# A change to a kernel

A Trainium2 kernel in raw Bass. Each change is traced through the code before it is run; then its result is given, and at the end why.

## The inputs

From the reference program:

~~~python
D_MODEL = 1024
BATCH = 1
SEQ = 256
DEPTH = 2
CHUNK = 64
Q_BLOCK = 128
ROPE_THETA = 500000.0
NORM_EPS = 1e-6
N_MIXERS = 2
DA_HEADS = 8
DA_HEAD_DIM = D_MODEL // (2 * DA_HEADS)
DA_ROT = DA_HEAD_DIM // 4
MLA_HEADS = 16
MLA_Q_RANK = 384
MLA_KV_RANK = 256
MLA_NOPE = 64
MLA_ROPE = 32
MLA_V = 64
FFN_HIDDEN = 2816
CONV_WIDTH = 3
N_DA_LAYERS = (DEPTH + N_MIXERS - 1) // N_MIXERS
N_MLA_LAYERS = DEPTH // N_MIXERS
N_CONV_LAYERS = (DEPTH + N_MIXERS - 1) // N_MIXERS
N_ATTN_LAYERS = DEPTH // N_MIXERS
N_HEADS = 16
N_KV_HEADS = 4
HEAD_DIM = D_MODEL // N_HEADS
GROUP = N_HEADS // N_KV_HEADS
WINDOW = 128
BLOCK = 128
NEG_INF = -1e30
N_BUCKETS = 32
MAX_DISTANCE = 128
PEER_HEADS = 8
N_KEYS = 128
N_EXPERTS = N_KEYS * N_KEYS
PEER_TOPK = 16
QUERY_DIM = 256
SUB_DIM = QUERY_DIM // 2
PEER_CHUNK = 128
RMS_EPS = 1e-6
_drawn_inputs = setup_inputs
def setup_inputs(seed=0):
    out = dict(first_inputs(seed))
    for name, value in second_inputs(seed + 1).items():
        if name != "x":
            out[name + "_2"] = value
    return out
def setup_inputs(seed=0):
    import zlib
    import numpy as np
    out = dict(_drawn_inputs(seed))
    spreads = {}
    factors = {'attn_norm_g': 2.85,
     'ffn_norm_g': 4.421,
     'da_subln_g': 4.836,
     'mla_q_norm_g': 8.0,
     'mla_kv_norm_g': 8.0,
     'ffn_conv_b': 4.578,
     'final_norm_g': 4.127,
     'attn_norm_g_2': 8.0,
     'attn_sink_2': 8.0,
     'rel_bias_2': 8.0,
     'ffn_norm_g_2': 8.0,
     'peer_w_q_2': 3.814,
     'peer_subkeys_2': 3.816,
     'peer_u_2': 4.225,
     'peer_v_2': 3.794,
     'final_norm_g_2': 2.879}
    for name, (base, spread) in spreads.items():
        noise = np.random.default_rng([zlib.crc32(name.encode()), seed]).standard_normal(out[name].shape)
        drawn = base * np.exp(spread * noise) if base else spread * noise
        out[name] = __import__('jax').numpy.asarray(drawn.astype(out[name].dtype))
    for name, factor in factors.items():
        out[name] = (out[name] * factor).astype(out[name].dtype)
    return out
~~~

## The kernel

This version passes the check below. Parts that the changes do not touch are left out, as marked.

~~~python
from contextlib import ExitStack
import numpy as np
import concourse.bass as bass
from concourse import mybir
ALU = mybir.AluOpType
ACT = mybir.ActivationFunctionType
AX = mybir.AxisListType
F32 = mybir.dt.float32
F32R = mybir.dt.float32r
U32 = mybir.dt.uint32
P = 128
T = 256
# ... lines 13 to 28 left out
BLK = 1024
# ... lines 30 to 85 left out
def program(nc, I, consts, hot, laid_columns, laid_rows, out):
# ... lines 87 to 127 left out
        B = plan[f"peer{layer}"][0]
        return B + i if i < LEAD else B + 2 * i - 1
    def v_block(layer, i):
        B = plan[f"peer{layer}"][0] + LEAD
# ... lines 132 to 134 left out
    with ExitStack() as ctx:
# ... lines 136 to 148 left out
        raw = sb("raw", [P, RING, BLK])
        hi_at = here[0]
        hi = sb("hi", [P, RING, BLK], F32R)
        lo_at = here[0]
        lo = sb("lo", [P, RING, BLK], F32R)
# ... lines 154 to 159 left out
        early = sb("early", [P, RING, BLK], F32, offset=hi_at)
# ... lines 161 to 171 left out
        PS = ctx.enter_context(nc.psum_tensor("PS", [P, 8, 512], F32))
# ... lines 173 to 200 left out
        def S(name):
            if name not in sems:
                sems[name] = ctx.enter_context(nc.semaphore(name))
            return sems[name]
# ... lines 205 to 247 left out
        da.S, da.PT = view(12288, 16, 384), view(18432, 4, 384)
# ... lines 249 to 265 left out
        mla.S, mla.PT = view(17728, 16, 384), view(23872, 8, 384)
# ... lines 267 to 284 left out
        gqa.S, gqa.PT = view(7168, 16, 512), view(23552, 4, 512)
# ... lines 286 to 350 left out
        def _(pe):
# ... lines 352 to 459 left out
            def turn(name, src):
                base, kcs = xt[name]
                for j in range((kcs + 1) // 2):
                    ks = [k for k in (2 * j, 2 * j + 1) if k < kcs]
                    b = aux((name, j), [(xt_lo, base + ks[-1] + 1)])
# ... lines 465 to 469 left out
            def norm(name):
                base, kcs = xt[name]
                b = [aux((name, j), [(xt_lo, base + 2 * j + 2)]) for j in range(4)]
# ... lines 473 to 486 left out
                fresh[0] = base
# ... lines 488 to 716 left out
            def ffn(layer, nm):
                norm(nm)
                B, G0 = plan[f"up{layer}"]
                done = S("conv_read")
# ... lines 721 to 723 left out
                base = 11 * layer
                g = 2
                with pe.Fori(0, 4, 1) as it:
                    for g in (2, 3):
                        pe.wait_ge(done, base + g - 1 + it * 2)
                        paired_group(B + 4 * g, G0 + g, it * 8)
                pe.wait_ge(done, base + 9)
                paired_group(B + 40, G0 + 10)
                for g in (9, 10):
                    acc_free[G0 + g] = [(done, base + g + 1)]
# ... lines 734 to 781 left out
        def _(act):
            cp = nc.scalar
            def split(B, size=BLK, ex=0):
                s = B % RING
                act.wait_ge(raw_in[s], landed[B] + 4 * ex)
                if B >= RING:
                    act.wait_ge(split_used, B - RING + 1 + ex)
                cp.activation(hi[:, s, 0:size], raw[:, s, 0:size], ACT.Copy).then_inc(hi_made, 1)
            nxt = [0]
            def splits_to(B):
                while nxt[0] < B:
                    split(nxt[0], sizes.get(nxt[0], BLK))
                    nxt[0] += 1
            def turned(name, gain, first=0):
                base, kcs = xt[name]
# ... lines 797 to 879 left out
                        for t in range(TT):
                            cp.activation(da.sq[:, t, h % 4 * a.e:(h % 4 + 1) * a.e], da.O[:, t, h * a.e:(h + 1) * a.e], ACT.Square,
                                          accum_out=sst[:, t * DA_H + h:t * DA_H + h + 1]).then_inc(S("da_sq_made"), 1)
                    if a is gqa and s == a.nsub:
                        act.wait_ge(S("sink_diff"), 1)
                        cp.activation(sink_e, sink_e, ACT.Tanh).then_inc(S("sink_tanh"), 1)
                    if a is gqa and s == a.nsub + 1:
                        act.wait_ge(S("sink_recip"), 1)
                        cp.activation(sink_e, sink_e, ACT.Square, scale=2.0, bias=minus1).then_inc(S("sink_exp"), 1)
                splits_to(plan[f"{nm}_wo"][0] + AHEAD)
                if a is da:
                    act.wait_ge(S("da_ms_made"), 1)
                    cp.activation(rst_root, sst, ACT.Sqrt).then_inc(S("da_rt_made"), 1)
            def after(B):
                act.wait_ge(split_used, B)
            def load(dst, src):
                act.dma_start(dst, src).then_inc(params_in, 16)
            load(con[:, P:], consts[:, P:])
            load(lamv, laid_rows[:, 0:4 * DA_DH].rearrange("o (k d) -> o k d", d=DA_DH).to_broadcast([P, 4, DA_DH]))
            load(sinks, laid_rows[:, 4 * DA_DH:].to_broadcast([P, GQA_H]))
            load(subg, I["da_subln_g"].rearrange("l (p o) -> p (l o)", o=1))
            load(hotv[0:BUCKETS + 1, :], hot[:, 0:512])
            load(relv[0:BUCKETS, :], I["rel_bias_2"])
            load(relv[BUCKETS:BUCKETS + 1, :], hot[BUCKETS:BUCKETS + 1, 512:])
            act.wait_ge(S("columns_in"), 16)
            norm("n0", G_ATTN)
            splits_to(1)
            act.wait_ge(S("rstd_made"), 1)
            B, G0 = plan["da_qkv"]
            def qkv_copy(g, it=0):
                ex = it * 2
                act.wait_ge(split_used, B + 4 * g + 4 + ex * 4)
                src = PS[:, 2 * ((G0 + g) % 2), :]
                if g >= 4:
                    cp.activation(vda[:, 0, 4 * g - 16:4 * g - 12, 0:2 * DA_DH],
                                  src.rearrange("p (h e) -> p h e", e=2 * DA_DH), ACT.Copy,
                                  scale=rstd[:, 0:1]).then_inc(S("copied_act"), 1)
                else:
                    cp.activation(qkv[:, 0, bass.ds(g * 512 + ex * 512, 512)], src, ACT.Copy,
                                  scale=rstd[:, 0:1]).then_inc(S("copied_act"), 1)
            splits_to(4)
            with act.Fori(0, 2, 1) as it:
                for g in (0, 1):
                    for b in range(4):
                        split(B + 4 * (g + 1) + b, BLK, it * 8)
                    qkv_copy(g, it)
            for b in range(4):
                split(B + 20 + b)
            qkv_copy(4)
            qkv_copy(5)
            nxt[0] = B + 24
            act.wait_ge(S("rel_table"), 1)
            act.dma_start(dtab, dsb[0:GQA_H, :]).then_inc(S("table_out"), 16)
            attention(da)
            act.wait_ge(S("table_out"), 16)
            turned("oda", subg)
            splits_to(plan["da_wo"][0] + 8 + 2)
            def ffn(layer, nm, gain):
                norm(nm, gain)
                B, G0 = plan[f"up{layer}"]
                base = 11 * layer
                W = W_FFN + layer * 8 * FT
                def conv_a(g, it=0):
                    act.wait_ge(split_used, B + 4 * g + 4 + it * 8)
                    for n in range(4):
                        col = (2 * g + n if n < 2 else FT + 2 * g + n - 2) + it * 4
                        cp.activation(cbuf[:, g % 2, n, :], PS[:, 2 * ((G0 + g) % 2) + n // 2, (n % 2) * T:(n % 2 + 1) * T],
                                      ACT.Identity, scale=pT[:, bass.ds(W + 4 * FT + col, 1)],
                                      bias=pT[:, bass.ds(W + 6 * FT + col, 1)]).then_inc(S("conv_a"), 1)
                def silu(g, it=0):
                    act.wait_ge(S("conv_made"), 4 * (base + g) + 4 + it * 8)
                    cp.activation(sil[:, g % 2, :], cbuf[:, g % 2, 0:2, :].rearrange("p a b -> p (a b)"),
                                  ACT.Tanh, scale=0.5).then_inc(S("silu_made"), 1)
                def hi_out(g, it=0):
                    act.wait_ge(S("prod_made"), base + g + 1 + it * 2)
                    cp.activation(actH[:, bass.ds(2 * g + it * 4, 2), :].rearrange("p a b -> p (a b)"), prod[:, g % 2, :],
                                  ACT.Copy).then_inc(S("act_hi"), 1)
                def step(g, it=0):
                    split(B + 4 * g + 5, BLK, it * 8)
                    conv_a(g, it)
# ... lines 960 to 974 stand in the diff
            ffn(0, "n1", G_FFN)
            norm("n2", G_ATTN + KD)
            def rows_linear(name, groups, dst, after=(), normed=None):
                B, G0 = plan[name]
                ends = []
                for per, ncol, _ in groups:
                    B += len(per)
                    ends.append(B)
                def one(g):
                    splits_to(ends[g])
                def copy(g):
                    act.wait_ge(split_used, ends[g])
                    o = dst(0, g)
                    ps = PS[:, 2 * ((G0 + g) % 2), 0:groups[g][1]]
                    if normed is None:
                        cp.copy(o, ps).then_inc(S("copied_act"), 1)
                    else:
                        act.wait_ge(S("rstd_made"), 2 * norms[normed][0] + 1)
                        cp.activation(o, ps, ACT.Copy, scale=rstd[:, 0:1]).then_inc(S("copied_act"), 1)
                one(0)
                for g in range(len(groups)):
                    if g + 1 < len(groups):
                        one(g + 1)
                    copy(g)
                    if g in after:
                        after[g]()
            copies = tcopies["mla_in"]
            def squares(x, c0, c1):
                act.wait_ge(S("copied_dve"), copies + x + 1)
                act.wait_ge(S("copied_act"), copies + x + 1)
                for t in range(TT):
                    cp.activation(XS[:, t, c0:c1], proj[:, t, c0:c1], ACT.Square,
                                  accum_out=sst[:, 2 * x + t:2 * x + t + 1]).then_inc(S("mla_sq"), 1)
                act.wait_ge(S("mla_ms"), x + 1)
                cp.activation(sst[:, 4 + 2 * x:6 + 2 * x], sst[:, 2 * x:2 * x + 2], ACT.Sqrt).then_inc(S("mla_rt"), 1)
            def q_part():
                squares(0, 0, MLA_QR)
                splits_to(plan["mla_uq"][0] + 1)
            rows_linear("mla_in", [([2] * 4, 512, 0), ([4, 4], 160, 0)],
                        lambda t, g: proj[:, t, 0:512] if g == 0 else proj[:, t, 512:672], {0: q_part}, "n2")
            turned("mcq", G_MQ)
            splits_to(plan["mla_uq"][0] + 2)
            squares(1, MLA_QR, MLA_QR + MLA_KR)
            splits_to(plan["mla_uq"][0] + AHEAD)
            rows_linear("mla_uq", [([2, 1], 512, 0)] * 3,
                        lambda t, g: arena[:, 1344 + t * 1536 + g * 512:1344 + t * 1536 + (g + 1) * 512],
                        {0: lambda: turned("mck", G_MKV, MLA_QR // P)})
            B, G0 = plan["mla_ukv"]
            splits_to(B + 1)
            for g in range(4):
                if g < 3:
                    splits_to(B + g + 2)
                act.wait_ge(split_used, B + g + 1)
                both = PS[:, 2 * ((G0 + g) % 2), :].rearrange("p (h c d) -> p h c d", h=4, c=2)
                cp.copy(mv[:, 0, 4 * g:4 * g + 4, 0:MLA_V], both[:, :, 1, :]).then_inc(S("mla_v0"), 1)
                cp.copy(mk[:, 0, 4 * g:4 * g + 4, 0:MLA_NOPE], both[:, :, 0, :]).then_inc(S("copied_act"), 1)
            attention(mla)
            turned("omla", None)
            splits_to(plan["mla_wo"][0] + 8 + 2)
            ffn(1, "n3", G_FFN + KD)
            norm("f0")
            norm("n4", G_CONV2)
            B, G0 = plan["cin"]
            splits_to(B + 4)
            for g in range(6):
                if g < 5:
                    splits_to(B + 4 * g + 8)
                if g < 2:
                    act.wait_ge(split_used, B + 4 * g + 4)
                    p = 2 * ((G0 + g) % 2)
                    cp.copy(cvC[:, 4 * g:4 * g + 4, :].rearrange("p (a c) b -> p a (c b)", a=2), PS[:, p:p + 2, :]).then_inc(S("mix_read"), 1)
                elif g < 4:
                    act.wait_ge(S("mix_u"), g - 1)
                    for k in range(4 * (g - 2), 4 * (g - 1)):
                        cp.activation(cvZ[:, k, :], cvU[:, k, :], ACT.Copy,
                                      scale=pT[:, W_CONV2 + KD + k:W_CONV2 + KD + k + 1]).then_inc(S("mix_z"), 1)
                else:
                    act.wait_ge(S("mix_y"), g - 3)
                    k = 4 * (g - 4)
                    cp.copy(actH[:, k:k + 4, :], cvY[:, g - 4, :, :]).then_inc(S("mix_hi"), 1)
# ... lines 1055 to 1101 left out
            def peer(layer):
# ... lines 1103 to 1117 left out
                for p in range(RING):
                    act.wait_ge(S("lead_weighed"), h0 + 4 * p + 4)
                    split(M + p)
                with act.Fori(0, (LEAD - 2) // 4, 1) as it:
                    for p in range(4):
                        lead_high(p + 2, it * 4)
                        split(M + p + RING, BLK, it * 4)
                p0 = LEAD - 2
                with act.Fori(0, (P - LEAD - 2) // 2, 1) as it:
                    for x in range(2):
                        split(M + p0 + RING + 2 * x, BLK, it * 4)
                        gelu(LEAD + x, it * 2)
                        split(M + p0 + RING + 2 * x + 1, BLK, it * 4)
                split(B + 2 * P - 2)
                gelu(P - 2)
                split(B + 2 * P - 1)
# ... lines 1134 to 1158 left out
        def _(dve):
            V = nc.vector
            chain = [0]
            step = S("dve_step")
            def link(ins):
                chain[0] += 1
                ins.then_inc(step, 1)
                dve.wait_ge(step, chain[0])
            def last(instructions):
                for ins in instructions:
                    chain[0] += 1
                    ins.then_inc(step, 1)
                dve.wait_ge(step, chain[0])
            def split(B, size=BLK, ex=0):
                s = B % RING
                dve.wait_ge(hi_made, made(B) + ex)
                V.tensor_tensor(lo[:, s, 0:size], raw[:, s, 0:size], hi[:, s, 0:size].bitcast(F32),
                                ALU.subtract).then_inc(lo_made, 1)
# ... lines 1177 to 1199 left out
            def splits_to(B):
                while nxt[0] < B:
                    split(nxt[0], sizes.get(nxt[0], BLK))
                    nxt[0] += 1
            def turned(name, gain, first=0):
                base, kcs = xt[name]
                for k in range(kcs):
                    b = 4 + (aux_at[(name, k // 2)] - 1) % 4
                    dve.wait_ge(xt_hi, base + min(k - k % 2 + 2, kcs))
# ... lines 1209 to 1350 left out
                    return
                dve.wait_ge(S(f"{nm}_values_made"), a.nsub)
                parts = [sums_in(b) for b in range(5)]
                inv = rden.rearrange("p s t -> p (s t)")
                if a is gqa:
                    dve.wait_ge(S("sink_exp"), 1)
                    last([V.tensor_tensor(den[:, q:q + n], o[:, :, a.e], sink_e[:, q:q + n], ALU.add) for q, n, o in parts])
                    link(V.reciprocal(inv, den))
                else:
                    last([V.reciprocal(inv[:, q:q + n], o[:, :, a.e]) for q, n, o in parts])
                for q, n, o in parts:
                    cuts = [q] + [x for x in (16,) if q < x < q + n] + [q + n]
                    for x0, x1 in zip(cuts, cuts[1:]):
                        i = V.tensor_tensor(oview[:, x0 // 16, x0 % 16:x0 % 16 + x1 - x0, :], o[:, x0 - q:x1 - q, 0:a.e],
                                            inv[:, x0:x1].unsqueeze(2).to_broadcast([P, x1 - x0, a.e]), ALU.mult)
                    i.then_inc(S(f"{nm}_o_read"), 1)
                dve.wait_ge(S(f"{nm}_o_read"), 5)
                V.tensor_copy(rstd[:, 4:5], rstd[:, 0:1]).then_inc(S(f"{nm}_o_made2"), 2)
                splits_to(plan[f"{nm}_wo"][0] + 1)
            link(V.memset(minus1, -1.0))
            V.memset(ss, 1.0).then_inc(S("set_up"), 1)
            mean("n0", 0)
            root("n0", 0)
            dve.wait_ge(S("columns_in"), 16)
            turned("n0", G_ATTN)
            mean("n0", 1)
            splits_to(1)
            root("n0", 1)
            dve.wait_ge(S("rstd_made"), 2)
            B, G0 = plan["da_qkv"]
            def qkv_copy(g, it=0):
                dve.wait_ge(split_used, B + 4 * g + 4 + it * 8)
                src = PS[:, 2 * ((G0 + g) % 2) + 1, :]
                if g >= 4:
                    V.tensor_scalar(vda[:, 1, 4 * g - 16:4 * g - 12, 0:2 * DA_DH],
                                    src.rearrange("p (h e) -> p h e", e=2 * DA_DH), rstd[:, 1:2], None,
                                    ALU.mult).then_inc(S("copied_dve"), 1)
                else:
                    V.tensor_scalar(qkv[:, 1, bass.ds(g * 512 + it * 1024, 512)], src, rstd[:, 1:2], None,
                                    ALU.mult).then_inc(S("copied_dve"), 1)
            splits_to(3)
            dve.wait_ge(params_in, 16 * N_PARAMS)
            link(V.tensor_tensor(lamp, lamv[:, 0:2, :], lamv[:, 2:4, :], ALU.mult))
            link(V.tensor_reduce(lam_sum, lamp, AX.X, ALU.add))
            exp_small(lam_sum, lamt[:, 0:2], lamt[:, 2:4].bitcast(mybir.dt.int32), lamt[:, 4:6], lamt[:, 6:8])
            link(V.tensor_scalar(sinks, sinks, 0.25, None, ALU.mult))
            link(V.tensor_scalar(neg_sinks, sinks, -1.0, None, ALU.mult))
            link(V.tensor_scalar(subg, subg, 1.0 - LAMBDA_INIT, None, ALU.mult))
            link(V.tensor_tensor(neg_lam, lam_sum[:, 1:2], lam_sum[:, 0:1], ALU.subtract))
            link(V.tensor_scalar(neg_lam, neg_lam, -LAMBDA_INIT, None, ALU.add))
            splits_to(4)
            heads = qkv[:, :, 0:2 * D].rearrange("p t (x g d) -> p t x g d", x=2, d=DA_DH)
            R = DA_ROT // 2
            def rope_heads(x, t):
                dve.wait_ge(S("copied_act"), 2 * x + 2)
                dve.wait_ge(S("copied_dve"), 2 * x + 2)
                cos = con[:, C_DCOS + t * R:C_DCOS + (t + 1) * R].unsqueeze(1).to_broadcast([P, 16, R])
                sin = con[:, C_DSIN + t * R:C_DSIN + (t + 1) * R].unsqueeze(1).to_broadcast([P, 16, R])
                rope(heads[:, t, x, :, 0:R], heads[:, t, x, :, R:2 * R], cos, sin, da.tmp[:, 0, t, 0:16], da.tmp[:, 1, t, 0:16])
            clear_keys(da)
            for g in range(5):
                for b in range(4):
                    split(B + 4 * (g + 1) + b)
                    if g in (2, 4) and b % 2:
                        rope_heads(g // 2 - 1, b // 2)
                if g == 4:
                    V.tensor_copy(small[:, 5:6], neg_lam).then_inc(S("da_rows_ready"), 1)
                qkv_copy(g)
                if g == 1:
                    dve.wait_ge(aux_full, aux_at["rel"])
                    V.tensor_scalar(dsb[0:GQA_H, :], PS[0:GQA_H, 4 + (aux_at["rel"] - 1) % 4, :], 0.25, None,
                                    ALU.mult).then_inc(S("rel_table"), 1)
            qkv_copy(5)
            nxt[0] = B + 24
            attention(da)
            turned("oda", subg)
            wide("da_wo", 8, "n1", G_FFN)
            def ffn(layer):
                B, G0 = plan[f"up{layer}"]
                base = 11 * layer
# ... lines 1431 to 1438 stand in the diff
                        i = V.scalar_tensor_tensor(c, u, pT[:, bass.ds(W + tap * 2 * FT + col, 1)], c, ALU.mult, ALU.add)
                        i.then_inc(S("conv_b") if back == 1 else S("conv_made"), 1)
                def prod_out(g, it=0):
                    dve.wait_ge(S("conv_made"), 4 * (base + g) + 4 + it * 8)
                    dve.wait_ge(S("silu_made"), base + g + 1 + it * 2)
                    gate = cbuf[:, g % 2, 0:2, :].rearrange("p a b -> p (a b)")
                    V.scalar_tensor_tensor(sil[:, g % 2, :], sil[:, g % 2, :], 1.0, gate, ALU.add, ALU.mult).then_inc(S("gate_made"), 1)
                    dve.wait_ge(S("gate_made"), base + g + 1 + it * 2)
                    V.scalar_tensor_tensor(prod[:, g % 2, :], sil[:, g % 2, :], 0.5, cbuf[:, g % 2, 2:4, :].rearrange("p a b -> p (a b)"),
                                           ALU.mult, ALU.mult).then_inc(S("prod_made"), 1)
                def lo_out(g, it=0):
                    dve.wait_ge(S("act_hi"), base + g + 1 + it * 2)
                    V.tensor_tensor(actL[:, bass.ds(2 * g + it * 4, 2), :].rearrange("p a b -> p (a b)"), prod[:, g % 2, :],
                                    actH[:, bass.ds(2 * g + it * 4, 2), :].rearrange("p a b -> p (a b)").bitcast(F32),
                                    ALU.subtract).then_inc(S("act_lo"), 1)
                def read(g, it=0):
                    dve.wait_ge(S("conv_made"), 4 * (base + g) + 4 + it * 8)
                    V.tensor_copy(rstd[:, 6:7], rstd[:, 0:1]).then_inc(S("conv_read"), 1)
                def step(g, it=0):
                    split(B + 4 * g + 5, BLK, it * 8)
                    conv(g, 1, it)
                    split(B + 4 * g + 6, BLK, it * 8)
                    conv(g, 2, it)
# ... lines 1462 to 1475 stand in the diff
            def rows_linear(name, groups, dst, after=(), normed=None):
                B, G0 = plan[name]
                ends = []
                for per, ncol, _ in groups:
                    B += len(per)
                    ends.append(B)
                def one(g):
                    splits_to(ends[g])
                one(0)
                for g in range(len(groups)):
                    if g + 1 < len(groups):
                        one(g + 1)
                    dve.wait_ge(split_used, ends[g])
                    ps = PS[:, 2 * ((G0 + g) % 2) + 1, 0:groups[g][1]]
                    if normed is None:
                        V.tensor_copy(dst(1, g), ps).then_inc(S("copied_dve"), 1)
                    else:
                        dve.wait_ge(S("rstd_made"), 2 * norms[normed][0] + 2)
                        V.tensor_scalar(dst(1, g), ps, rstd[:, 1:2], None, ALU.mult).then_inc(S("copied_dve"), 1)
                    if g in after:
                        after[g]()
            def scaled_part(x, c0, c1):
                m = slice(2 * x, 2 * x + 2)
                dve.wait_ge(S("mla_sq"), 2 * x + 2)
                V.tensor_scalar(sst[:, m], sst[:, m], 1.0 / (c1 - c0), EPS, ALU.mult, ALU.add).then_inc(S("mla_ms"), 1)
                dve.wait_ge(S("mla_rt"), x + 1)
                link(rsqrt(sst[:, m], sst[:, 4 + 2 * x:6 + 2 * x], sst[:, 8 + 2 * x:10 + 2 * x], sst[:, 12 + 2 * x:14 + 2 * x]))
                for t in range(TT):
                    V.tensor_scalar(proj[:, t, c0:c1], proj[:, t, c0:c1], sst[:, 8 + 2 * x + t:9 + 2 * x + t], None,
                                    ALU.mult).then_inc(S("mla_c_made"), 1)
            def q_part():
                dve.wait_ge(S("copied_act"), tcopies["mla_in"] + 1)
                scaled_part(0, 0, MLA_QR)
                splits_to(plan["mla_uq"][0] + 1)
            rows_linear("mla_in", [([2] * 4, 512, 0), ([4, 4], 160, 0)],
                        lambda t, g: proj[:, t, 0:512] if g == 0 else proj[:, t, 512:672], {0: q_part}, "n2")
            turned("mcq", G_MQ)
            splits_to(plan["mla_uq"][0] + 2)
            scaled_part(1, MLA_QR, MLA_QR + MLA_KR)
            splits_to(plan["mla_uq"][0] + AHEAD)
            dve.wait_ge(S("copied_act"), tcopies["mla_in"] + 2)
            R = MLA_ROPE // 2
            c0 = MLA_QR + MLA_KR
            for t in range(TT):
                cos = con[:, C_MCOS + t * R:C_MCOS + (t + 1) * R]
                sin = con[:, C_MSIN + t * R:C_MSIN + (t + 1) * R]
                rope(proj[:, t, c0:c0 + R], proj[:, t, c0 + R:c0 + 2 * R], cos, sin, mla.ktmp[:, 0, t], mla.ktmp[:, 1, t],
                     mla.kpe[:, t, 0:R], mla.kpe[:, t, R:2 * R])
            for t in range(TT):
                link(V.tensor_copy(mk[:, t, :, MLA_NOPE:MLA_DQK], mla.kpe[:, t, :].unsqueeze(1).to_broadcast([P, MLA_H, MLA_ROPE])))
            rows_linear("mla_uq", [([2, 1], 512, 0)] * 3,
                        lambda t, g: arena[:, 1344 + t * 1536 + g * 512:1344 + t * 1536 + (g + 1) * 512],
                        {0: lambda: turned("mck", G_MKV, MLA_QR // P)})
            B, G0 = plan["mla_ukv"]
            splits_to(B + 1)
            link(V.memset(mv[:, :, :, MLA_V:MLA_V + 1], 1.0))
            def rope_q(t):
                dve.wait_ge(S("copied_act"), tcopies["mla_uq"] + 3)
                dve.wait_ge(S("copied_dve"), tcopies["mla_uq"] + 3)
                cos = con[:, C_MCOS + t * R:C_MCOS + (t + 1) * R].unsqueeze(1).to_broadcast([P, MLA_H, R])
                sin = con[:, C_MSIN + t * R:C_MSIN + (t + 1) * R].unsqueeze(1).to_broadcast([P, MLA_H, R])
                rope(mq[:, t, :, MLA_NOPE:MLA_NOPE + R], mq[:, t, :, MLA_NOPE + R:MLA_DQK], cos, sin,
                     mla.tmp[:, 0, t], mla.tmp[:, 1, t])
            for g in range(4):
                if g < 3:
                    splits_to(B + g + 2)
                dve.wait_ge(split_used, B + g + 1)
                both = PS[:, 2 * ((G0 + g) % 2) + 1, :].rearrange("p (h c d) -> p h c d", h=4, c=2)
                V.tensor_copy(mv[:, 1, 4 * g:4 * g + 4, 0:MLA_V], both[:, :, 1, :]).then_inc(S("mla_v1"), 1)
                V.tensor_copy(mk[:, 1, 4 * g:4 * g + 4, 0:MLA_NOPE], both[:, :, 0, :]).then_inc(S("copied_dve"), 1)
                if g < TT:
                    rope_q(g)
            dve.wait_ge(S("copied_act"), tcopies["mla_ukv"] + 4)
            dve.wait_ge(S("copied_dve"), tcopies["mla_ukv"] + 4)
            dve.wait_ge(S("mla_v0"), 4)
            dve.wait_ge(S("mla_v1"), 4)
            V.tensor_copy(small[:, 5:6], neg_lam).then_inc(S("mla_rows_ready"), 1)
            attention(mla)
            turned("omla", None)
            wide("mla_wo", 8, "n3", G_FFN + KD)
# ... lines 1556 to 1587 left out
            def routing(layer):
# ... lines 1589 to 1629 left out
                V.tensor_tensor(cand2[:, :, :, 0:TOPK], tv, tv[:, :, :, 0:1].to_broadcast([P, TT, PH, TOPK]), ALU.subtract).then_inc(step, 1)
                chain[0] += 1
                dve.wait_ge(step, chain[0])
# ... lines 1633 to 1691 left out
            def peer(layer):
# ... lines 1693 to 1704 left out
                split(M)
                for p in (1, 2):
                    for i in range(4 * p + 4, 4 * p + 8):
                        weigh_lead(i)
                    split(M + p)
                for p in range(3, LEAD - 13):
                    weigh_lead(p + 13)
                    split(M + p)
                for n in range(4):
                    x_low(n)
                    split(M + LEAD - 13 + n)
# ... lines 1716 to 1720 left out
                for p in range(LEAD - 9, LEAD + 3):
                    split(M + p)
                p0 = LEAD + 3
                with dve.Fori(0, (P - LEAD - 2) // 2, 1) as it:
                    for x in range(2):
                        add_parts(LEAD + x, it * 2)
                        split(M + p0 + 2 * x, BLK, it * 4)
                        split(M + p0 + 2 * x + 1, BLK, it * 4)
                add_parts(P - 2)
                split(B + 2 * P - 1)
# ... lines 1731 to 1937 left out
    arrays, I = {}, {}
# ... lines 1939 to 1948 left out
        I[name] = nc.dram_tensor("in_" + name, a.shape, mybir.dt.from_np(a.dtype), kind="ExternalInput").ap()
# ... lines 1950 to 1965 left out
~~~

## The check

Each version is built for the chip and then run in the instruction-level simulator with its race detector on. The run must end, and the outputs must be finite and agree with the reference within bounds. A version can fail by a data race, a semaphore race, a deadlock, NaN or inf, wrong values, a read of memory that it has not written, or a refusal by the build. The simulator fills memory that was never written with NaN and refuses most reads of bytes that still belong to an earlier tile.

## Change 1, to the kernel above

~~~diff
--- before.py
+++ after.py
@@ -960,15 +960,20 @@
                     split(B + 4 * g + 6, BLK, it * 8)
                     split(B + 4 * g + 7, BLK, it * 8)
                     silu(g, it)
-                    if g < 10:
-                        split(B + 4 * g + 8, BLK, it * 8)
+                    split(B + 4 * g + 8, BLK, it * 8)
                     hi_out(g, it)
+                def last_step(g):
+                    for b in range(5, 8):
+                        split(B + 4 * g + b)
+                    conv_a(g)
+                    silu(g)
+                    hi_out(g)
                 splits_to(B + 5)
                 cp.activation(small[:, 58:59], ss[:, 2:3], ACT.Tanh)
                 with act.Fori(0, 5, 1) as it:
                     for g in (0, 1):
                         step(g, it)
-                step(10)
+                last_step(10)
                 nxt[0] = B + 48
                 splits_to(B + 44 + 22)
                 splits_to(B + 44 + 22 + 2)
@@ -1431,8 +1436,12 @@
                 W = W_FFN + layer * 8 * FT
                 def conv(g, back, it=0):
                     tap = 2 - back
-                    dve.wait_ge(S("conv_a") if back == 1 else S("conv_b"), 4 * (base + g) + 4 + it * 8)
+                    done = S("conv_a") if back == 1 else S("conv_b")
+                    if g < 10:
+                        dve.wait_ge(done, 4 * (base + g) + 4 + it * 8)
                     for n in range(4):
+                        if g == 10 and n % 2 == 0:
+                            dve.wait_ge(done, 4 * (base + g) + n + 2)
                         col = (2 * g + n if n < 2 else FT + 2 * g + n - 2) + it * 4
                         c = cbuf[:, g % 2, n, back:T]
                         u = PS[:, 2 * ((G0 + g) % 2) + n // 2, (n % 2) * T:(n % 2 + 1) * T - back]
@@ -1462,14 +1471,21 @@
                     read(g, it)
                     split(B + 4 * g + 7, BLK, it * 8)
                     prod_out(g, it)
-                    if g < 10:
-                        split(B + 4 * g + 8, BLK, it * 8)
+                    split(B + 4 * g + 8, BLK, it * 8)
                     lo_out(g, it)
+                def last_step(g):
+                    for b in range(5, 8):
+                        split(B + 4 * g + b)
+                    conv(g, 1)
+                    conv(g, 2)
+                    read(g)
+                    prod_out(g)
+                    lo_out(g)
                 splits_to(B + 5)
                 with dve.Fori(0, 5, 1) as it:
                     for g in (0, 1):
                         step(g, it)
-                step(10)
+                last_step(10)
                 nxt[0] = B + 48
                 wide(f"down{layer}", 22, *(("f0", None) if layer else ("n2", G_ATTN + KD)))
             ffn(0)
~~~

### Trace

1. The diff, hunk by hunk.
 - ACT `step`: the guard `if g < 10` around `split(B + 4 * g + 8, ...)` goes; it touches the `raw`/`hi` rings, `hi_made`, `split_used`.
 - ACT `last_step(10)` replaces `step(10)`: splits B+45, B+46, B+47, then `conv_a`, `silu`, `hi_out`.
 - DVE `conv`: for g = 10 the single wait becomes two, before n = 0 (count +2) and n = 2 (count +4), on `conv_a` or `conv_b`; buffers `cbuf[:, 0]` and two PSUM banks.
 - DVE `step`: the same guard goes.
 - DVE `last_step(10)`: three splits, then `conv(g, 1)`, `conv(g, 2)`, `read`, `prod_out`, `lo_out`.

2. Guard removal. `step` is now called only from `for g in (0, 1)` inside the `Fori(0, 5, 1)` loops, so the guard was always true there. With base B, first trip g=0 splits up to B+8, g=1 up to B+12; trip 4 (it*8 = 32) g=1 splits B+41 to B+44. Then `last_step` takes B+45 to B+47 and `nxt[0] = B + 48`. The old `step(10)` also split exactly B+45, B+46, B+47. Nothing is skipped or doubled on either engine, and the orders of `hi_made` and `lo_made` stay ascending.

3. Ring depth. The definition of `RING` is in omitted lines, but `s = B % RING` is fixed at build time while the block advances by `it * 4` in `peer`, so RING divides 4. The up groups use four blocks each under this ring, with group 10 at B+40 to B+43 (`paired_group(B + 40, G0 + 10)`). RING = 4 is the natural reading.

4. Can moving the splits ahead of `conv_a(10)` stall ACT? With RING = 4, `act.wait_ge(split_used, B - RING + 1 + ex)` gives B+42, B+43, B+44 for blocks B+45, B+46, B+47. `conv_a(10)` itself waits `split_used` at B+4*10+4 = B+44. So the last split asks for no more PE progress than the instruction behind it.
 - PE's group 10 needs `pe.wait_ge(done, base + 9)`, that is `read(8)`, issued on DVE in trip 4, g = 0. Its blocks B+40 to B+43 are split in steps 8 and 9. None of that depends on step 10.
 - Landing of B+45 to B+47 reuses the raw slots of B+41 to B+43. The DMA queue's lines are omitted, but both ACT and DVE split those blocks in step 9, ahead of `last_step`.

5. The DVE side of the same question. `dve.wait_ge(hi_made, made(B) + ex)` for B+47 needs ACT's third split, which ACT issues before anything that waits for DVE's step 10. ACT's preceding `hi_out(9)` needs `prod_made` from `prod_out(9)`, before `last_step` on DVE; DVE's `lo_out(9)` needs `act_hi` from `hi_out(9)`, before `last_step` on ACT. No cycle forms. Overwriting `lo` is also guarded: `hi_made` for block X follows ACT's `split_used` wait for that slot.

6. The half wait on `conv_a`. For layer 0, base = 0: before step 10 the count is 40. ACT's `conv_a(10)` raises it to 41, 42, 43, 44 in order n = 0..3. DVE waits 42 before n = 0 and 44 before n = 2. For layer 1, base = 11: start 84, waits 86 and 88. n = 1 runs under the first wait, which covers ACT's writes of both n = 0 and n = 1 of `cbuf[:, 0, n, :]`. ACT executes its queue in strict order by the Trainium skill's TensorE page, so count 42 means exactly the first two.

7. Do ACT and DVE now meet in one PSUM bank? ACT reads `PS[:, 2 * ((G0 + g) % 2) + n // 2, ...]`; DVE's `u` uses the same index.
 - Let b = 2*((G0+10)%2). n = 0, 1 are in bank b, n = 2, 3 in bank b+1.
 - After count 42, ACT has finished with bank b and may still read b+1; DVE reads only b for n = 0, 1.
 - DVE reaches b+1 only after count 44, when ACT has finished.
 The Trainium skill's PSUM page says two engines in one bank and quadrant collide even on reads, so the cut matters; it falls exactly on the bank border. A cut at n = 1 would have collided; this one does not. PE finished both banks at `split_used` B+44, which ACT awaited before its first `conv_a`.

8. `conv(10, 2)` reads and rewrites `c` that `conv(10, 1)` wrote on the same engine. Is the read-after-write covered? The VectorE page says queue order alone does not make this safe. Wait 1 on `conv_b` is at +2, meaning n = 0 and n = 1 of the first pass are complete; wait 2 at +4 covers n = 2 and 3. The first-pass writes to n = 2, 3 that may still be in flight touch other columns of `cbuf`. Only DVE increments `conv_b`, in queue order, so neither threshold can be met by another increment.

9. Consumers of the finished sums. `read(10)` and `prod_out(10)` wait `conv_made` at 4*(base+10)+4, the full four; ACT's `silu(10)` does too. `read` releases the bank through `conv_read` = base+11, matched by `acc_free[G0 + g] = [(done, base + g + 1)]` on PE. So early release is excluded.

10. Reuse of the parity-0 buffers by g = 10. ACT's `conv_a(10)` overwrites `cbuf[:, 0]` last read by `prod_out(8)`; ACT passed `hi_out(8)`, which waits `prod_made` at base+9. `sil[:, 0]` is covered by the same wait. `prod[:, 0]` is rewritten by DVE after `lo_out(8)`, which waited `act_hi` at base+9, so ACT's read is over. Removing the splits between these instructions removed only `hi_made`, `raw_in` and `split_used` waits, none of which protected these buffers.

11. Legality. The operands keep their shapes; `it` is 0 in `last_step`, giving plain integer offsets as `step(10)` did. `scalar_tensor_tensor` still has one PSUM input. No tile is added.

12. Weighing. The riskiest new access is DVE's read of bank b while ACT reads bank b+1. It is closed by `dve.wait_ge(done, 4 * (base + g) + n + 2)` together with `n // 2` in the bank index. The reordered splits need no PE progress beyond what `conv_a(10)` already needs. The forecast is a pass; the remaining doubt lies in omitted DMA and PE lines.

Verdict before the run: it passes the check (chance of passing: 95 in 100).

### Result

The version passed the check. It also gave the right result on a Trainium2 chip.

## Why change 1 passed

A near version failed with a data race:

~~~text
PsumBankConflict: PSUM bank conflict (core 0): DVE READ(PS) and the earlier Activation READ(PS) both use PSUM bank 0, partitions 0-31, and nothing orders them: the earlier instruction is Activation instruction #304 and engine DVE is only synchronized with Activation instructions through #303.
Prior Instruction I-8504 : ACT Activation out=[dt.float32@arena_49_set+12544:[[32768, 128], [1, 256]]] in=[dt.float32@PS_set+256:[[4096, 128], [1, 256]], dt.float32@pT_60_set+246:[[445, 128], [1, 1]], dt.float32@pT_60_set+202:[[445, 128], [1, 1]], 0] func=ActivationFunctionType.Identity  update:S[conv_a]++1
[cut]
~~~

From that version to this one:

~~~diff
--- before.py
+++ after.py
@@ -1441,6 +1441,6 @@
                         dve.wait_ge(done, 4 * (base + g) + 4 + it * 8)
                     for n in range(4):
-                        if g == 10:
-                            dve.wait_ge(done, 4 * (base + g) + n + 1)
+                        if g == 10 and n % 2 == 0:
+                            dve.wait_ge(done, 4 * (base + g) + n + 2)
                         col = (2 * g + n if n < 2 else FT + 2 * g + n - 2) + it * 4
                         c = cbuf[:, g % 2, n, back:T]
~~~

The place that could most easily have broken is group 10's first tap. DVE now starts while ACT is still running `conv_a(10)`, and both engines read the same accumulator banks, `PS[:, 2 * ((G0 + g) % 2) + n // 2, ...]`. Columns n = 0, 1 share one bank and n = 2, 3 the next.

The line that keeps it right is `dve.wait_ge(done, 4 * (base + g) + n + 2)` under `n % 2 == 0`. DVE enters a bank only after ACT's second, and last, read of it; ACT may then be in the other bank only.

The near version waited `n + 1` before every n. Before n = 0 it had only ACT's first `conv_a` increment. The message names DVE reading PS against an earlier ACT read, "only synchronized with Activation instructions through #303", with #304 the earlier one. Instruction #304 reads at `PS_set+256`, which is the second 256-column half of bank 0, so n = 1, and its update is `conv_a`. Two reads suffice: the PSUM skill page counts a read against a read in one bank and quadrant as a collision, and the message applies the same rule.

The passing run covers the simulator and, as reported, the chip; the near version on a chip is not run.

The trace in hindsight. Step 7 decided it: it put n = 0, 1 in one bank and n = 2, 3 in the next, and its remark that "A cut at n = 1 would have collided" is what the near version's message shows. Step 6's counts recompute: 40 then 42 and 44 for base 0, 84 then 86 and 88 for base 11.

Steps 3 and 4 rested on left-out lines: RING = 4 was called the natural reading, and the DMA queue that lands B+45 to B+47 was not printed. The pass settles that neither hangs nor races in the simulator.

To carry over. When a wait on another engine's whole batch is cut into smaller waits and both engines read PSUM, check that each cut falls on a bank border, since two reads in one bank and quadrant already conflict.
